# A change to a kernel

A Trainium2 kernel in raw Bass. Each change is traced through the code before it is run; then its result is given, and at the end why.

## The inputs

From the reference program:

~~~python
D_MODEL = 1024
BATCH = 1
SEQ = 512
DEPTH = 1
N_META = 16
ATT_HEADS = 8
ATT_KV_HEADS = 2
ATT_HEAD_DIM = 64
ATT_REP = ATT_HEADS // ATT_KV_HEADS
WINDOW = 128
BLOCK = 128
GLA_HEADS = 4
GLA_DK = 64
GLA_DV = 128
GLA_RANK = 16
GLA_TAU = 16.0
GLA_CHUNK = 64
N_DIR = 2
ATT_WIDTH = ATT_HEADS * ATT_HEAD_DIM
ATT_KV_WIDTH = ATT_KV_HEADS * ATT_HEAD_DIM
GLA_QK_WIDTH = GLA_HEADS * GLA_DK
GLA_WIDTH = GLA_HEADS * GLA_DV
MIX_WIDTH = ATT_WIDTH + GLA_WIDTH
PROJ_WIDTHS = (ATT_WIDTH, ATT_KV_WIDTH, ATT_KV_WIDTH, GLA_QK_WIDTH, GLA_QK_WIDTH, GLA_WIDTH, GLA_WIDTH, N_DIR * GLA_RANK)
IN_WIDTH = sum(PROJ_WIDTHS)
SPLIT_POINTS = tuple(int(v) for v in np.cumsum(PROJ_WIDTHS)[:-1])
D_FF = 2816
LN_EPS = 1e-5
DN_ALPHA = (2.0 * DEPTH) ** 0.25
DN_BETA = (8.0 * DEPTH) ** -0.25
kernel_name = "hymba_swa_gla_macaron_deepnorm_encoder"
_drawn_inputs = setup_inputs
def setup_inputs(seed: int = 0) -> dict:
    key = jax.random.key(seed)
    ks = jax.random.split(key, 24)
    nrm = jax.random.normal
    f32 = jnp.float32
    def gain(k, shape):
        return 1.0 + 0.02 * nrm(k, shape, f32)
    def small(k, shape, s=0.02):
        return s * nrm(k, shape, f32)
    return {
        'x': nrm(ks[0], (BATCH, SEQ, D_MODEL), f32),
        'meta_tokens': nrm(ks[1], (N_META, D_MODEL), f32),
        'ln_in_g': gain(ks[2], (D_MODEL,)),
        'ln_in_b': small(ks[3], (D_MODEL,)),
        'ffn1_ln_g': gain(ks[4], (DEPTH, D_MODEL)),
        'ffn1_ln_b': small(ks[5], (DEPTH, D_MODEL)),
        'ffn1_w_gate': nrm(ks[6], (DEPTH, D_MODEL, D_FF), f32) * D_MODEL ** -0.5,
        'ffn1_w_up': nrm(ks[7], (DEPTH, D_MODEL, D_FF), f32) * D_MODEL ** -0.5,
        'ffn1_w_down': nrm(ks[8], (DEPTH, D_FF, D_MODEL), f32) * (D_FF ** -0.5 * DN_BETA),
        'w_in': nrm(ks[9], (DEPTH, D_MODEL, IN_WIDTH), f32) * D_MODEL ** -0.5,
        'attn_sink': small(ks[10], (DEPTH, ATT_HEADS), 0.5),
        'gla_gate_w2': nrm(ks[11], (DEPTH, N_DIR, GLA_RANK, GLA_QK_WIDTH), f32) * GLA_RANK ** -0.5,
        'gla_gate_b': small(ks[12], (DEPTH, N_DIR, GLA_QK_WIDTH), 0.1),
        'gla_norm_g': gain(ks[13], (DEPTH, GLA_DV)),
        'w_out': nrm(ks[14], (DEPTH, MIX_WIDTH, D_MODEL), f32) * (MIX_WIDTH ** -0.5 * DN_BETA),
        'mix_ln_g': gain(ks[15], (DEPTH, D_MODEL)),
        'mix_ln_b': small(ks[16], (DEPTH, D_MODEL)),
        'ffn2_w_gate': nrm(ks[17], (DEPTH, D_MODEL, D_FF), f32) * D_MODEL ** -0.5,
        'ffn2_w_up': nrm(ks[18], (DEPTH, D_MODEL, D_FF), f32) * D_MODEL ** -0.5,
        'ffn2_w_down': nrm(ks[19], (DEPTH, D_FF, D_MODEL), f32) * (D_FF ** -0.5 * DN_BETA),
        'ffn2_ln_g': gain(ks[20], (DEPTH, D_MODEL)),
        'ffn2_ln_b': small(ks[21], (DEPTH, D_MODEL)),
    }
def setup_inputs(seed=0):
    import zlib
    import numpy as np
    out = dict(_drawn_inputs(seed))
    spreads = {}
    factors = {'attn_sink': 25.626,
     'gla_gate_b': 6.229,
     'gla_norm_g': 23.912,
     'mix_ln_g': 2.828,
     'mix_ln_b': 2.817,
     'ffn2_ln_g': 8.71,
     'ffn2_ln_b': 8.111}
    for name, (base, spread) in spreads.items():
        noise = np.random.default_rng([zlib.crc32(name.encode()), seed]).standard_normal(out[name].shape)
        drawn = base * np.exp(spread * noise) if base else spread * noise
        out[name] = __import__('jax').numpy.asarray(drawn.astype(out[name].dtype))
    for name, factor in factors.items():
        out[name] = (out[name] * factor).astype(out[name].dtype)
    return out
~~~

## The kernel

This version passes the check below. Parts that the changes do not touch are left out, as marked.

~~~python
import itertools
from contextlib import ExitStack
import numpy as np
import concourse.bass as bass
from concourse import mybir
F32 = mybir.dt.float32
F16 = mybir.dt.float16
I32 = mybir.dt.int32
ALU = mybir.AluOpType
ACT = mybir.ActivationFunctionType
AX = mybir.AxisListType
LARGEST = bass.bass_isa.ReduceOp.max
P = 128
D_MODEL, SEQ, N_META = 1024, 512, 16
T = SEQ + N_META
HALF = T // 2
KD = D_MODEL // P
D_FF = 2816
KF = D_FF // P
HEADS, GROUPS, DH = 8, 2, 64
REP = HEADS // GROUPS
WINDOW = BLOCK = 128
NB = SEQ // BLOCK
G_HEADS, DK, DV, RANK, TAU = 4, 64, 128, 16, 16.0
N_DIR = 2
PAIRS = G_HEADS * DK // P
CH = 88
NCH = T // CH
# ... lines 29 to 34 left out
KEYS = T + 1
S_MID = N_META + 1 + 3 * BLOCK
S_END = N_META + 1 + 2 * BLOCK
C_G = [0, 16, 32, 48]
C_B = [8, 24, 40, 56]
C_NORM = 64
C_GATE = 65
C_SINK = 69
N_PAR = C_SINK + HEADS
N_GU, N_DN = KF, KD
IN_COLS = [N_DIR * RANK + 2 * P] + [2 * P] * 8
N_IN, N_OUT = len(IN_COLS), KD // 2
GU = [0, N_GU + N_DN + N_IN + N_OUT]
DN = [GU[0] + N_GU, GU[1] + N_GU]
IN0 = DN[0] + N_DN
OUT0 = IN0 + N_IN
GU_COLS = 2 * KD * P
# ... lines 52 to 58 stand in the diff
EXP_TOP = 14
XF_GU, XF_IN, XF_INQ, XF_FOUND = [0, 2], 1, 3, 4
KF_A = KF - 3
HID, HID_B, MIX = [0, 3], [1, 4], 2
N_FOUND = 5
N_XF = XF_FOUND + N_FOUND
N_SUM = KD - 2
HI_STEPS = [5, 7, 11, 15]
LO_STEPS = [3, 5, 5, 9, 9, 15]
NORM_SUMS = [0, 2]
NORM_STEPS = 6
# ... lines 70 to 76 stand in the diff
            return ctx.enter_context(nc.sbuf_tensor(name, shape, dt))
        def sem(name):
            return ctx.enter_context(nc.semaphore(name))
        PS = ctx.enter_context(nc.psum_tensor("PS", [P, 8, 512], F32))
        H = sb("H", [P, KD, T])
        X = sb("X", [P, KD, T])
        xs = sb("xs", [P, 2, KD, T], F16)
        stage = sb("stage", [P, 2, SLOT])
        wsp = sb("wsp", [P, 2, 2, SLOT], F16)
        big = sb("big", [P, (KF + 2) * T])
        hid = big[:, :].rearrange("p (m t) -> p m t", m=KF + 2)
        hid_s = big[:, :].bitcast(F16).rearrange("p (m s t) -> p m s t", m=KF + 2, s=2)
        tmp_a = sb("tmp_a", [P, 2, T])
# ... lines 90 to 105 left out
        xscale = sb("xscale", [P, 3])
        xinv = sb("xinv", [P, N_XF])
        par_s = sb("par_s", [P, 48])
# ... lines 109 to 117 left out
        ones = sb("ones", [P, P])
        ones_dv = sb("ones_dv", [P, P])
        eps = sb("eps", [P, 2])
        par = sb("par", [P, N_PAR])
        ident = sb("ident", [P, P])
        masks = sb("masks", [CH, N_DIR, CH])
        reset = sb("reset", [P, T])
        w2 = sb("w2", [N_DIR * RANK, N_DIR, PAIRS * P])
        rel = sb("rel", [P, S_MID + S_END])
        head = sb("head", [P, REP + HEADS])
        sinks = sb("sinks", [P, HEADS])
# ... lines 129 to 134 stand in the diff
        def part(pool, shape):
            buf, start, size = pools[pool]
            n = int(np.prod(shape[1:]))
            pools[pool][1] += n
            assert start + n <= size, (pool, start, n, size)
            ap = buf[0:shape[0], start:start + n]
            if len(shape) == 2:
                return ap
            names = "abcd"[:len(shape) - 1]
            return ap.rearrange(f"p ({' '.join(names)}) -> p {' '.join(names)}",
                                **{n: s for n, s in zip(names, shape[1:])})
        mix = part("big", [P, KD, T])
# ... lines 147 to 170 left out
        pools["big"][1] = mark_gv
        PT = [part(pool, [P, GROUPS, 4, REP * BLOCK]) for pool in ("X", "big")]
        rel_1 = part("arena", [P, S_MID + S_END])
        rels = (rel, rel_1)
        gO = mix[:, REP:KD, :]
        pools["X"][1] = 0
        o_squares, o_rms = [[part(pool, [P, 2, T]) for pool in ("X", "arena")] for _ in range(2)]
        scores = tmp_a[:, :, :].rearrange("p a t -> p (a t)")[:, 0:2 * 402]
        scores2 = tmp_b[:, :, :].rearrange("p a t -> p (a t)")[:, 0:2 * 402]
        N_UNIT = NB * REP
        smin = sb("smin", [P, 2 * N_UNIT])
        ssum = sb("ssum", [P, 2 * N_UNIT])
# ... lines 183 to 189 stand in the diff
        ready0 = sem("ready0")
        x_summed = sem("x_summed")
        mean_ready = sem("mean_ready")
        centred = sem("centred")
        squared = sem("squared")
        sq_added = sem("sq_added")
        std_ready = sem("std_ready")
        rstd_ready = sem("rstd_ready")
        normed = sem("normed")
        warmed = sem("warmed")
        h_ready = sem("h_ready")
# ... lines 201 to 211 left out
        b_step = sem("b_step")
# ... lines 213 to 218 left out
        x_hi = sem("x_hi")
        x_ready = sem("x_ready")
# ... lines 221 to 230 left out
        res_half = sem("res_half")
        res_done = sem("res_done")
# ... lines 233 to 281 left out
        def pair(bank, rows=P):
# ... lines 283 to 285 left out
        def tokens(late, ap):
# ... lines 287 to 291 left out
        Z = N_DIR * RANK
# ... lines 293 to 306 left out
        def chunk(ap, c):
# ... lines 308 to 313 left out
        def token_half(L, h):
            if L < 2:
                return slice(h * HALF, (h + 1) * HALF)
            return slice(N_META + h * SEQ // 2, N_META + (h + 1) * SEQ // 2)
        def ln_bank(L, square, h):
            return 4 * square + (h if L < 2 else 2 * h + 1)
        def ln_width(L):
            return HALF if L < 2 else SEQ // 2
# ... lines 322 to 332 stand in the diff
        @block.sync
        def _(sp):
            def load_gu(f, m, slot):
                sp.dma_start(stage[:, slot, 0:KD * P], gate[f][m]).then_inc(w_loaded[slot], 16)
                sp.dma_start(stage[:, slot, KD * P:GU_COLS], up[f][m]).then_inc(w_loaded[slot], 16)
            def load_halves(src, slot, cols):
# ... lines 339 to 351 stand in the diff
                        load_gu(f, 2 * i + 2 + t, (GU[f] + t) % 2)
                with sp.Fori(0, N_DN // 2) as i:
                    for t in range(2):
                        sp.wait_ge(w_ready, DN[f] - 1 + t + 2 * i)
                        load_halves(down[f][2 * i + t], (DN[f] + t) % 2, DN_COLS)
                if f == 0:
                    for n in range(N_IN):
                        sp.wait_ge(w_ready, IN0 + n - 1)
                        load_halves(w_in[n], (IN0 + n) % 2, KD * IN_COLS[n])
                    for n in range(N_OUT):
# ... lines 362 to 368 stand in the diff
        def _(pe):
            def sum_tiles(L):
                pe.wait_ge(x_summed, sums_before(L) + N_SUM)
                for h in range(2):
# ... lines 373 to 391 stand in the diff
                def products(g, k, wp, xp, h):
                    w = wsp[:, slot, wp, (g * KD + k) * P:(g * KD + k + 1) * P]
                    if h is None:
                        dst, x = acc(1, 4 * s + 2 * g), tokens(1, xs[:, xp, k, :])
                    else:
# ... lines 397 to 403 stand in the diff
                            for h in [None] if f else range(2):
                                mm = products(g, k, wp, xp, h)
                else:
                    for g, k in itertools.product(range(2), range(KD)):
                        for wp, xp in PRODUCTS:
                            for h in [None] if f else range(2):
                                mm = products(g, k, wp, xp, h)
                mm.then_inc(gu_ready, 1)
            def res_tile(late, r, s, w, src, kt, k_sem=None, k0=0, norm=None, split_at=None, before_b=None):
                pe.wait_ge(res_done, r + 1)
                for k in range(kt):
                    if norm is not None and k == kt - 3:
                        sum_tiles(norm)
                    if k == split_at:
                        mm.then_inc(res_ready, 1)
                        if before_b is not None:
                            pe.wait_ge(*before_b)
                    if k_sem is not None:
                        pe.wait_ge(k_sem, k0 + k + 1)
                    b = split_at is not None and k >= split_at
                    for wp, xp in PRODUCTS:
                        for h in [None] if late else range(2):
                            dst = acc(1, 4 * b + 2 * s) if late else PS[:, 4 * b + 2 * s + h, 0:HALF]
                            x = tokens(1, src(xp, k)) if late else src(xp, k)[:, h * HALF:(h + 1) * HALF]
                            mm = nc.tensor.matmul(dst, w(wp, k), x, start=k in (0, split_at) and wp + xp == 0,
                                                  stop=k + 1 in (kt, split_at) and xp == 1)
                mm.then_inc(res_ready if split_at is None else res_ready_b, 1)
# ... lines 431 to 449 left out
            def first_proj_tiles():
                pe.wait_ge(w_ready, IN0 + 1)
                for k, n in itertools.product(range(KD), range(2)):
                    kind, _, c, col = TILES[n]
                    m = Z if kind == "z" else P
                    for wp, xp in PRODUCTS:
                        if n == 0 and wp == 0:
                            pe.wait_ge((x_hi, x_ready)[xp], ln_tile(1, k) + 1)
# ... lines 458 to 688 left out
            def att_transposes(u):
                n, j = UNITS[u]
                _, blocks = unit_keys(n)
                for g in range(GROUPS):
# ... lines 693 to 701 left out
                    for b, lo in enumerate([0] + [SINK_COL + 1 + BLOCK * b for b in range(len(blocks))]):
                        mm = nc.tensor.transpose(PS[:, 4 + i % 3, b * P:(b + 1) * P], p[:, lo:lo + P], ident[:, :])
                    mm.then_inc(pt_ready, 1)
            def att_values(n, part):
# ... lines 706 to 714 left out
                for i in range(2) if part == 0 else range(2, len(keys)):
                    rows = BLOCK if keys[i] else N_META
                    for g in range(GROUPS):
                        mm = nc.tensor.matmul(PS[DH * g:DH * (g + 1), 7, 0:cols], av[0:rows, keys[i], DH * g:DH * (g + 1)],
                                              PT[n % 2][0:rows, g, i, 0:cols], start=i == 0, stop=i == len(keys) - 1)
                if part:
                    mm.then_inc(att_ready, 1)
            def out_part(n, gla):
                c = OUT0 + n // 2
                if gla:
                    pe.wait_ge(w_ready, c + 1)
                    pe.wait_ge(res_done, KD + n + 1)
# ... lines 727 to 730 left out
                for k in range(REP, KD) if gla else range(REP):
# ... lines 732 to 735 left out
                    for wp, xp in PRODUCTS:
                        w = w_view(c % 2, wp, KD, 2 * P)[:, k, P * (n % 2):P * (n % 2 + 1)]
                        mm = nc.tensor.matmul(acc(1, 2 * (n % 2)), w, tokens(1, xs[:, xp, k, :]),
                                              start=gla and k == REP and wp + xp == 0, stop=not gla and k == REP - 1 and xp == 1)
                if not gla:
                    mm.then_inc(res_ready, 1)
# ... lines 742 to 748 stand in the diff
            att_scores(0)
            att_scores(1)
            for u in range(len(UNITS)):
                att_transposes(u)
# ... lines 753 to 765 left out
                out_part(n, False)
            layer_norm(2)
            ffn(1)
            layer_norm(3)
# ... lines 770 to 803 stand in the diff
                                         bias=par[:, C_B[L] + k:C_B[L] + k + 1]).then_inc(h_ready, 1)
            def split_hi(c, slot, cols):
                act.wait_ge(w_scale, 4 * c + 3)
                nc.scalar.activation(wsp[:, slot, 0, 0:cols], stage[:, slot, 0:cols], ACT.Copy,
                                     scale=wscale[:, slot:slot + 1]).then_inc(w_hi, 1)
            def silu_tile(c, slot, m, s, f):
                act.wait_ge(gu_ready, KF * f + m + 1)
                act.wait_ge(out_scale, c + 1)
                nc.scalar.activation(tokens(f, tmp_a[:, s, :]), acc(f, 4 * s), ACT.Silu,
                                     scale=oscale[:, slot:slot + 1]).then_inc(silu_ready, 1)
            def ffn(f):
# ... lines 815 to 824 left out
                def hidden_hi(first, last):
                    for m in range(first, last):
# ... lines 827 to 832 left out
                        nc.scalar.activation(hid_s[:, m, 0, ln_cols(2 * f)], hid[:, m + 2, ln_cols(2 * f)], ACT.Copy,
                                             scale=hscale[:, i:i + 1]).then_inc(hs_hi, 1)
# ... lines 835 to 992 left out
            def norm_squares(j):
                act.wait_ge(o_done, NCH * (j + 1))
                for a in range(2):
                    nc.scalar.activation(o_squares[j][:, a, N_META:T], gO[:, 2 * j + a, N_META:T], ACT.Square).then_inc(o_sq, 1)
            def norm_root(h):
                j, a = divmod(h, 2)
                act.wait_ge(o_ssum, h + 1)
                nc.scalar.activation(o_rms[j][:, a, N_META:T], PS[:, 6 + a, 0:SEQ], ACT.Sqrt,
                                     bias=eps[:, 0:1]).then_inc(o_std, 1)
            def att_exp(u):
                cols = unit_cols(u)
                for g in range(GROUPS):
# ... lines 1005 to 1007 left out
                    nc.scalar.activation(p, p, ACT.Exp, scale=-1.0, bias=smin[:, i:i + 1],
                                         accum_out=ssum[:, i:i + 1]).then_inc(p_exp, 1)
            def att_copy(u):
# ... lines 1011 to 1016 left out
                for g in range(GROUPS):
                    act.wait_ge(pt_ready, 2 * u + g + 1)
                    nc.scalar.activation(PT[n % 2][:, g, 0:k, j * P:(j + 1) * P],
                                         PS[:, 4 + (2 * u + g) % 3, 0:k * P].rearrange("p (k n) -> p k n", n=P), ACT.Copy).then_inc(pt_out, 1)
            def block_cols(n):
                return slice(N_META + n * BLOCK, N_META + (n + 1) * BLOCK)
            def att_out_hi(n):
                act.wait_ge(att_ready, n + 1)
                act.wait_ge(h_step, 4 * MIX + 3)
                nc.scalar.activation(xs[:, 0, 0:REP, block_cols(n)], PS[:, 7, :].rearrange("p (r m) -> p r m", r=REP), ACT.Copy,
                                     scale=hscale[:, MIX:MIX + 1]).then_inc(att_hi, 1)
            def gla_out_hi(h):
                act.wait_ge(o_final, h + 1)
# ... lines 1030 to 1037 stand in the diff
            act.dma_start(rel[:, :], rel_in).then_inc(const_loaded, 16)
            act.dma_start(head[:, :], head_in).then_inc(const_loaded, 16)
            ffn(0)
            layer_norm(1, (IN0 + 1, (IN0 + 1) % 2, KD * 2 * P))
            mixer_projections()
# ... lines 1043 to 1054 left out
            for n in range(N_OUT):
# ... lines 1056 to 1058 left out
                split_hi(c, c % 2, OUT_COLS if n < N_OUT - 1 else GU_COLS)
            layer_norm(2, (GU[1] + 1, (GU[1] + 1) % 2, GU_COLS))
            ffn(1)
            layer_norm(3)
        @block.vector
        def _(dve):
            def add_tile(L, n):
                dve.wait_ge(res_done, 2 + KD * (L - 1) + n + 1)
                if n > 1:
                    dve.wait_ge(x_summed, sums_before(L) + n - 1)
# ... lines 1069 to 1094 stand in the diff
                    if k >= 2 and L < 3:
                        split_lo(k - 2)
                if L < 3:
                    split_lo(KD - 2)
                    split_lo(KD - 1)
            def scale_of(largest, e, neg, scale, inv, signal, at):
                nc.vector.tensor_scalar(e, largest.bitcast(I32), EXP_MASK, None, ALU.bitwise_and).then_inc(signal, 1)
                dve.wait_ge(signal, at + 1)
                nc.vector.tensor_scalar(neg, e, (EXP_TOP + 1) * EXP_ONE, -1.0, ALU.max, ALU.mult).then_inc(signal, 1)
                dve.wait_ge(signal, at + 2)
                nc.vector.tensor_scalar(scale.bitcast(I32), neg, (2 * 127 + EXP_TOP) * EXP_ONE, None, ALU.add).then_inc(signal, 1)
                nc.vector.tensor_scalar(inv.bitcast(I32), neg, -1.0, -EXP_TOP * EXP_ONE, ALU.mult, ALU.add).then_inc(signal, 1)
# ... lines 1107 to 1109 left out
            def chunk_max(c, slot, half_c, cols, tile=None, f=0):
                one = slice(slot, slot + 1)
                if tile is not None:
                    dve.wait_ge(hid_done, 2 + KF * f + tile + 1)
                dve.wait_ge(w_loaded[slot], 32 * half_c + 32)
                nc.vector.tensor_reduce(cmax[:, one], stage[:, slot, 0:cols], AX.X, ALU.max,
                                        apply_absolute_value=True).then_inc(w_max, 1)
                if tile is not None:
                    hidden_max(f, tile)
# ... lines 1119 to 1121 left out
            def chunk_scale(c, slot, xf=None, used=None):
                one = slice(slot, slot + 1)
                dve.wait_ge(w_all, c + 1)
                scale_of(call[:, one], cexp[:, one], cneg[:, one], wscale[:, one], winv[:, one], w_scale, 4 * c)
                if used is not None:
                    dve.wait_ge(proj_done, used)
                if xf is not None:
                    out_scale_of(c, slot, xf)
            def chunk_lo(c, slot, cols):
                one = slice(slot, slot + 1)
                dve.wait_ge(w_hi, c + 1)
                nc.vector.scalar_tensor_tensor(wsp[:, slot, 1, 0:cols], stage[:, slot, 0:cols], wscale[:, one],
                                               wsp[:, slot, 0, 0:cols], ALU.mult, ALU.subtract).then_inc(w_ready, 1)
            def out_scale_of(c, slot, xf):
                dve.wait_ge(w_scale, 4 * c + 4)
                nc.vector.tensor_tensor(oscale[:, slot:slot + 1], winv[:, slot:slot + 1], xinv[:, xf:xf + 1],
                                        ALU.mult).then_inc(out_scale, 1)
            def hidden_tile(m, slot, s, f):
                dve.wait_ge(silu_ready, KF * f + m + 1)
                nc.vector.scalar_tensor_tensor(tokens(f, hid[:, m + 2, :]), acc(f, 4 * s + 2), oscale[:, slot:slot + 1],
                                               tokens(f, tmp_a[:, s, :]), ALU.mult, ALU.mult).then_inc(hid_done, 1)
            def residual_tile(n, s, r, slot, L, r_b=None):
                last = n == KD - 1
                dve.wait_ge(res_ready, r + 1)
                late = L > 1
                def add(bank, scale, to):
# ... lines 1148 to 1459 left out
            def att_max(u):
# ... lines 1461 to 1465 left out
                for g in range(GROUPS):
# ... lines 1467 to 1469 left out
                    bias, slope = rels[g][:, start:start + cols], slopes()[h]
# ... lines 1471 to 1475 left out
                    nc.vector.tensor_tensor_reduce(out=score_buf(i)[:, 0:cols], in0=PS[:, 2 * (u % 2) + g, 0:cols], in1=bias, scale=-slope,
                                                   scalar=-NEG, op0=ALU.add, op1=ALU.min,
                                                   accum_out=smin[:, i:i + 1]).then_inc(s_max, 1)
            def att_norm(u):
                for g in range(GROUPS):
                    i = 2 * u + g
                    dve.wait_ge(p_exp, i + 1)
                    nc.vector.reciprocal(srec[:, i:i + 1], ssum[:, i:i + 1]).then_inc(p_rec, 1)
                for g in range(GROUPS):
# ... lines 1485 to 1487 left out
                    nc.vector.tensor_scalar(p, p, srec[:, i:i + 1], None, ALU.mult).then_inc(p_norm, 1)
            def att_out_lo(n):
                t = slice(N_META + n * BLOCK, N_META + (n + 1) * BLOCK)
                dve.wait_ge(att_hi, n + 1)
                nc.vector.scalar_tensor_tensor(xs[:, 1, 0:REP, t], PS[:, 7, :].rearrange("p (r m) -> p r m", r=REP),
                                               hscale[:, MIX:MIX + 1], xs[:, 0, 0:REP, t], ALU.mult, ALU.subtract).then_inc(m_ready, 1)
            def gla_out_lo(h):
                dve.wait_ge(o_hi, h + 1)
                nc.vector.scalar_tensor_tensor(xs[:, 1, REP + h, N_META:T], gO[:, h, N_META:T], hscale[:, MIX:MIX + 1],
                                               xs[:, 0, REP + h, N_META:T], ALU.mult, ALU.subtract).then_inc(o_lo, 1)
            def layer_norm_scales():
                dve.wait_ge(par_loaded, 16)
# ... lines 1500 to 1503 left out
                nc.vector.scalar_tensor_tensor(bound[:, :], gain_bias[:, :, 0], D_MODEL ** 0.5, gain_bias[:, :, 1],
                                               ALU.mult, ALU.add).then_inc(b_step, 1)
                dve.wait_ge(b_step, 1)
                scale_of(bound[:, :], bexp[:, :], bneg[:, :], xscale[:, :], xinv[:, 0:3], b_step, 1)
                dve.wait_ge(b_step, 5)
                nc.vector.tensor_scalar(xinv[:, XF_INQ:XF_INQ + 1], xinv[:, XF_IN:XF_IN + 1], DH ** -0.5, None,
                                        ALU.mult).then_inc(b_step, 1)
                for L in range(3):
                    nc.vector.tensor_scalar(par_s[:, 16 * L:16 * L + 16], par[:, 16 * L:16 * L + 16], xscale[:, L:L + 1], None,
                                            ALU.mult).then_inc(b_step, 1)
                dve.wait_ge(b_step, B_STEPS)
# ... lines 1515 to 1532 stand in the diff
            mixer_projections()
            dve.wait_ge(o_done, PAIRS * NCH)
            nc.vector.tensor_copy(rel_1[:, :], rel[:, :]).then_inc(rel_copied, 1)
            att_max(0)
# ... lines 1537 to 1554 left out
            for n in range(N_OUT):
                c = OUT0 + n
                out_scale_of(c, c % 2, XF_FOUND + MIX)
                last = n == N_OUT - 1
# ... lines 1559 to 1572 left out
        def _(pool):
            nc.gpsimd.memset(ones[:, :], 1.0 / D_MODEL).then_inc(ready0, 1)
            nc.gpsimd.memset(ones_dv[:, :], 1.0 / DV).then_inc(ready0, 1)
            nc.gpsimd.memset(eps[:, 0:1], EPS).then_inc(ready0, 1)
            nc.gpsimd.memset(eps[:, 1:2], EPS / ALPHA ** 2).then_inc(ready0, 1)
            nc.gpsimd.memset(kT[:, SINK_COL:SINK_COL + 1], 0.0).then_inc(ready0, 1)
            nc.gpsimd.memset(mmax[:, G_HEADS + 1:G_HEADS + 2], 0.0).then_inc(ready0, 1)
# ... lines 1580 to 1587 left out
            pool.wait_ge(ready0, 6)
            nc.gpsimd.partition_all_reduce(warm[:, 0:1], ones[:, 0:1], P, LARGEST).then_inc(warmed, 1)
# ... lines 1590 to 1601 left out
def shape_constants():
# ... lines 1603 to 1606 left out
    rel = np.concatenate([zeros, band, zeros, band[:, BLOCK:]], 1)
    half = np.arange(P)[:, None] // DH
    head = np.zeros((P, REP + HEADS), np.float32)
# ... lines 1610 to 1612 left out
    masks = np.stack([s <= t, s > t], 1).astype(np.float32)
    reset = np.ones((P, T), np.float32)
    reset[:, ::CH] = 0.0
    return {"rel": rel, "head": head,
            "ident": np.eye(P, dtype=np.float32), "masks": masks, "reset": reset}
def lay_out(x, meta_tokens, ln_in_g, ln_in_b, ffn1_ln_g, ffn1_ln_b, ffn1_w_gate, ffn1_w_up, ffn1_w_down,
            w_in, attn_sink, gla_gate_w2, gla_gate_b, gla_norm_g, w_out, mix_ln_g, mix_ln_b,
            ffn2_w_gate, ffn2_w_up, ffn2_w_down, ffn2_ln_g, ffn2_ln_b):
    def kcols(w):
        return w.reshape(-1, P, w.shape[1]).transpose(1, 0, 2)
    def chunks(w, cols):
# ... lines 1624 to 1631 stand in the diff
    cols.append(np.broadcast_to(attn_sink.reshape(1, HEADS), (P, HEADS)))
    arrays["params"] = np.concatenate(cols, 1)
    w2 = np.zeros((N_DIR * RANK, N_DIR, PAIRS * P), gla_gate_w2.dtype)
    for d in range(N_DIR):
        w2[d * RANK:(d + 1) * RANK, d] = gla_gate_w2[0, d]
    arrays["w2"] = w2
    for f, (g, u, dn) in enumerate([(ffn1_w_gate, ffn1_w_up, ffn1_w_down), (ffn2_w_gate, ffn2_w_up, ffn2_w_down)]):
        arrays[f"gate{f}"] = chunks(g[0], P)
        arrays[f"up{f}"] = chunks(u[0], P)
        arrays[f"down{f}"] = chunks(dn[0], P)
    at = np.cumsum([0, HEADS * DH, GROUPS * DH, GROUPS * DH, G_HEADS * DK, G_HEADS * DK, G_HEADS * DV, G_HEADS * DV,
# ... lines 1643 to 1647 left out
    for n, ws in enumerate(groups):
        arrays[f"w_in{n}"] = kcols(np.concatenate(ws, 1)).reshape(P, -1)
    wo = w_out[0]
    att = wo[:HEADS * DH].reshape(GROUPS, REP, DH, D_MODEL).transpose(1, 0, 2, 3).reshape(-1, D_MODEL)
    arrays["w_out"] = chunks(np.concatenate([att, wo[HEADS * DH:]], 0), 2 * P)
    return arrays
def kernel(**inputs):
    import concourse.bacc as bacc
    from concourse.bass_utils import run_bass_kernel_spmd
    arrays = lay_out(**{k: np.asarray(v) for k, v in inputs.items()})
    arrays.update(shape_constants())
    arrays = {k: np.ascontiguousarray(v) for k, v in arrays.items()}
# ... lines 1660 to 1666 stand in the diff
    y = r.results[0]["out_T"]
    return np.ascontiguousarray(y.reshape(D_MODEL, SEQ).T.reshape(1, SEQ, D_MODEL))
~~~

## The check

Each version is built for the chip and then run in the instruction-level simulator with its race detector on. The run must end, and the outputs must be finite and agree with the reference within bounds. A version can fail by a data race, a semaphore race, a deadlock, NaN or inf, wrong values, a read of memory that it has not written, or a refusal by the build. The simulator fills memory that was never written with NaN and refuses most reads of bytes that still belong to an earlier tile.

## Change 1, to the kernel above

~~~diff
--- before.py
+++ after.py
@@ -52,7 +52,8 @@
 DN_COLS = KF * P
 OUT_COLS = KD * 2 * P
 SLOT = DN_COLS
-N_CONST = 6
+N_CONST = 5
+N_TOK = SEQ // P
 PRODUCTS = ((0, 0), (1, 0), (0, 1))
 EXP_MASK = 0x7F800000
 EXP_ONE = float(1 << 23)
@@ -70,7 +71,7 @@
 B_STEPS = 9
 def slopes():
     return [2.0 ** (-8.0 * (i + 1) / HEADS) for i in range(HEADS)]
-def build(nc, xT, params, rel_in, head_in, ident_in, masks_in, reset_in, w2_in,
+def build(nc, x_in, meta_in, params, rel_in, head_in, ident_in, masks_in, reset_in, w2_in,
           gate, up, down, w_in, w_out, out):
     with ExitStack() as ctx:
         def sb(name, shape, dt=F32):
@@ -129,6 +130,7 @@
         qscale = sb("qscale", [P, REP])
         credit = sb("credit", [1, 6])
         warm = sb("warm", [P, 2])
+        tok_stat = sb("tok_stat", [P, 4, N_TOK + 1])
         arena = sb("arena", [P, 9616])
         pools = {"big": [big, 0, (KF + 2) * T], "arena": [arena, 0, 9616],
                  "X": [X[:, :, :].rearrange("p k t -> p (k t)"), 0, KD * T]}
@@ -183,7 +185,39 @@
         srec = sb("srec", [P, 2 * N_UNIT])
         def score_buf(n):
             return (scores, scores2)[n // 2 % 2].rearrange("p (a t) -> p a t", a=2)[:, n % 2, :]
-        x_loaded = [sem(f"x_loaded{i}") for i in range(2)]
+        x_tok = X[:, :, :].rearrange("p k t -> p (k t)")[:, 0:N_TOK * D_MODEL].rearrange("p (i d) -> p i d", i=N_TOK)
+        meta_x, meta_ones = tmp_a[:, 0, 0:P], tmp_a[:, 0, P:2 * P]
+        tok_scratch = big[:, 0:(N_TOK + 2) * D_MODEL].rearrange("p (i d) -> p i d", d=D_MODEL)
+        def tok(q, i):
+            return tok_stat[:, q, i:i + 1]
+        SUM, MEAN, VAR, ROOT = range(4)
+        META = N_TOK
+        x_loaded = [sem(f"x_loaded{i}") for i in range(N_TOK)]
+        meta_loaded = sem("meta_loaded")
+        ident_loaded = sem("ident_loaded")
+        tok_sum = sem("tok_sum")
+        tok_sum_2 = sem("tok_sum_2")
+        tok_mean = sem("tok_mean")
+        tok_sq = sem("tok_sq")
+        tok_std = sem("tok_std")
+        tok_rstd = sem("tok_rstd")
+        tok_normed = sem("tok_normed")
+        tok_turned = sem("tok_turned")
+        h_in = sem("h_in")
+        h_in_v = sem("h_in_v")
+        meta_sum = sem("meta_sum")
+        meta_avg = sem("meta_avg")
+        meta_mean = sem("meta_mean")
+        meta_sq = sem("meta_sq")
+        meta_var = sem("meta_var")
+        meta_std = sem("meta_std")
+        meta_rstd = sem("meta_rstd")
+        meta_normed = sem("meta_normed")
+        meta_turned = sem("meta_turned")
+        meta_gain = sem("meta_gain")
+        meta_h = sem("meta_h")
+        meta_hi = sem("meta_hi")
+        meta_lo = sem("meta_lo")
         par_loaded = sem("par_loaded")
         const_loaded = sem("const_loaded")
         w_loaded = [sem(f"w_loaded{i}") for i in range(2)]
@@ -322,11 +356,13 @@
         def ln_cols(L):
             return slice(0 if L < 2 else N_META, T)
         def ln_step(L, h, k):
-            return 2 * KD * L + KD * h + k
+            return 2 * KD * (L - 1) + KD * h + k
         def ln_tile(L, k):
             return KD * L + k
+        def ln_late(L, k):
+            return KD * (L - 1) + k
         def sums_before(L):
-            return 2 + N_SUM * (L - 1) if L else 0
+            return N_SUM * (L - 1)
         x_sum = rstd
         squares = tmp_b[:, :, :].rearrange("p a (h c) -> p (a h) c", h=2)
         block = ctx.enter_context(nc.Block())
@@ -339,13 +375,16 @@
                 h = cols // 2
                 sp.dma_start(stage[:, slot, 0:h], src[:, 0:h]).then_inc(w_loaded[slot], 16)
                 sp.dma_start(stage[:, slot, h:cols], src[:, h:cols]).then_inc(w_loaded[slot], 16)
-            for h in range(2):
-                sp.dma_start(X[:, :, token_half(0, h)], xT[h].rearrange("p (k t) -> p k t", k=KD)).then_inc(x_loaded[h], 16)
+            for i in range(N_TOK):
+                sp.dma_start(x_tok[:, i, :], x_in[i]).then_inc(x_loaded[i], 16)
+                if i == 1:
+                    load_gu(0, 0, 0)
+            load_gu(0, 1, 1)
             for f in range(2):
                 for m in range(2):
                     if f:
                         sp.wait_ge(w_ready, GU[f] + m - 1)
-                    load_gu(f, m, (GU[f] + m) % 2)
+                        load_gu(f, m, (GU[f] + m) % 2)
                 with sp.Fori(0, (N_GU - 2) // 2) as i:
                     for t in range(2):
                         sp.wait_ge(w_ready, GU[f] + 1 + t + 2 * i)
@@ -362,7 +401,7 @@
                         sp.wait_ge(w_ready, OUT0 + n - 1)
                         load_halves(w_out[n], (OUT0 + n) % 2, OUT_COLS)
             for k in range(KD):
-                sp.wait_ge(h_ready, ln_tile(3, k) + 1)
+                sp.wait_ge(h_ready, ln_late(3, k) + 1)
                 sp.dma_start(out[k], H[:, k, N_META:T]).then_inc(out_done, 16)
             sp.wait_ge(out_done, 16 * KD)
         @block.tensor
@@ -373,19 +412,37 @@
                     nc.tensor.matmul(PS[:, ln_bank(L, 0, h), 0:ln_width(L)], ones[:, :], x_sum[:, token_half(L, h)], start=True, stop=False)
             def layer_norm(L):
                 for h in range(2):
-                    if L:
-                        pe.wait_ge(*((res_half, L) if h == 0 else (res_done, 2 + KD * L)))
-                        last = X[:, KD - 1, token_half(L, h)]
-                    else:
-                        pe.wait_ge(x_summed, h + 1)
-                        last = x_sum[:, token_half(L, h)]
-                    nc.tensor.matmul(PS[:, ln_bank(L, 0, h), 0:ln_width(L)], ones[:, :], last, start=L == 0, stop=True).then_inc(mean_ready, 1)
+                    pe.wait_ge(*((res_half, L) if h == 0 else (res_done, 2 + KD * L)))
+                    nc.tensor.matmul(PS[:, ln_bank(L, 0, h), 0:ln_width(L)], ones[:, :], X[:, KD - 1, token_half(L, h)],
+                                     start=False, stop=True).then_inc(mean_ready, 1)
                 for h in range(2):
                     for k in range(KD):
                         n = ln_step(L, h, k)
                         pe.wait_ge(squared, n + 1)
                         nc.tensor.matmul(PS[:, ln_bank(L, 1, h), 0:ln_width(L)], ones[:, :], squares[:, n % 4, 0:ln_width(L)],
                                          start=k == 0, stop=k == KD - 1).then_inc(sq_added, 1)
+            def turn(k, i):
+                return nc.tensor.transpose(PS[:, 4 + k % 4, P * i:P * (i + 1)], x_tok[:, i, P * k:P * (k + 1)], ident[:, :])
+            def start_tokens():
+                pe.wait_ge(meta_sum, 1)
+                nc.tensor.matmul(PS[:, 3, P:P + 1], meta_ones, tok(SUM, META), start=True, stop=True).then_inc(meta_avg, 1)
+                pe.wait_ge(meta_sq, 1)
+                nc.tensor.matmul(PS[:, 3, P + 1:P + 2], meta_ones, tok(VAR, META), start=True, stop=True).then_inc(meta_var, 1)
+                pe.wait_ge(ident_loaded, 16)
+                for i in range(N_TOK):
+                    pe.wait_ge(tok_normed, i + 1)
+                    for k in range(4):
+                        mm = turn(k, i)
+                        if i == N_TOK - 1:
+                            mm.then_inc(tok_turned, 1)
+                    if i == 1:
+                        pe.wait_ge(meta_normed, 1)
+                        nc.tensor.transpose(PS[:, 3, 0:P], meta_x, ident[:, :]).then_inc(meta_turned, 1)
+            def turn_late(k):
+                pe.wait_ge(x_ready, k - 3)
+                for i in range(N_TOK):
+                    mm = turn(k, i)
+                mm.then_inc(tok_turned, 1)
             def gu_tile(c, slot, m, s, f, first=False):
                 pe.wait_ge(w_ready, c + 1)
                 pe.wait_ge(hid_done, KF * f + m + 1)
@@ -397,7 +454,11 @@
                         dst, x = acc_half(f, 4 * s + 2 * g, h), xs[:, xp, k, token_half(2 * f, h)]
                     return nc.tensor.matmul(dst, w, x, start=k == 0 and wp + xp == 0, stop=k == KD - 1 and xp == 1)
                 if first:
+                    if f == 0:
+                        pe.wait_ge(meta_lo, 1)
                     for k, g in itertools.product(range(KD), range(2)):
+                        if f == 0 and g == 1 and k >= 1 and k + 3 < KD:
+                            turn_late(k + 3)
                         for wp, xp in PRODUCTS:
                             if g == 0 and wp == 0:
                                 pe.wait_ge((x_hi, x_ready)[xp], ln_tile(2 * f, k) + 1)
@@ -742,7 +803,7 @@
             for s in (hid_done, res_done, proj_done):
                 pe.wait_ge(s, 2)
             pe.wait_ge(ready0, 6)
-            layer_norm(0)
+            start_tokens()
             ffn(0)
             layer_norm(1)
             mixer_projections()
@@ -770,34 +831,67 @@
         @block.scalar
         def _(act):
             act.dma_start(par[:, :], params).then_inc(par_loaded, 16)
+            act.dma_start(tmp_a[:, 0, 0:2 * P], meta_in).then_inc(meta_loaded, 16)
+            act.dma_start(ident[:, :], ident_in).then_inc(ident_loaded, 16)
             def square(L, h, k):
                 n = ln_step(L, h, k)
                 act.wait_ge(centred, n + 1)
                 if n >= 4:
                     act.wait_ge(sq_added, n - 3)
                 nc.scalar.activation(squares[:, n % 4, 0:ln_width(L)], X[:, k, token_half(L, h)], ACT.Square).then_inc(squared, 1)
-            def layer_norm(L, chunk=None, chunk_0=None):
-                if L == 0:
-                    act.wait_ge(par_loaded, 16)
-                    act.wait_ge(ready0, 6)
+            def tok_square(i):
+                act.wait_ge(tok_mean, i + 1)
+                nc.scalar.activation(tok_scratch[:, i, :], x_tok[:, i, :], ACT.Square, bias=tok(MEAN, i),
+                                     accum_out=tok(VAR, i)).then_inc(tok_sq, 1)
+            def tok_root(i):
+                act.wait_ge(tok_sq, i + 1)
+                nc.scalar.activation(tok(ROOT, i), tok(VAR, i), ACT.Sqrt, bias=eps[:, 0:1],
+                                     scale=1.0 / D_MODEL).then_inc(tok_std, 1)
+            def start_tokens():
+                act.wait_ge(ready0, 6)
+                nc.scalar.activation(warm[:, 1:2], eps[:, 0:1], ACT.Sqrt).then_inc(warmed, 1)
+                act.wait_ge(meta_mean, 1)
+                nc.scalar.activation(tok_scratch[:, META, 0:P], meta_x, ACT.Square, bias=tok(MEAN, META),
+                                     accum_out=tok(VAR, META)).then_inc(meta_sq, 1)
+                tok_square(0)
+                tok_root(0)
+                act.wait_ge(meta_var, 1)
+                nc.scalar.activation(tok(ROOT, META), PS[:, 3, P + 1:P + 2], ACT.Sqrt, bias=eps[:, 0:1]).then_inc(meta_std, 1)
+                tok_square(1)
+                tok_root(1)
+                act.wait_ge(x_loaded[2], 16)
+                nc.scalar.activation(tok_scratch[:, N_TOK + 1, :], x_tok[:, 2, :], ACT.Copy, accum_out=tok(SUM, 2)).then_inc(tok_sum_2, 1)
+                tok_square(2)
+                tok_root(2)
+                split_hi(0, 0, GU_COLS)
+                tok_square(3)
+                tok_root(3)
+                act.wait_ge(meta_h, 1)
+                nc.scalar.activation(xs[:, 0, :, 0:N_META], H[:, :, 0:N_META], ACT.Copy, scale=xscale[:, 0:1]).then_inc(meta_hi, 1)
+                for k in range(KD):
+                    if k == 5:
+                        split_hi(GU[0] + 1, 1, GU_COLS)
+                    x = PS[:, 4 + k % 4, 0:SEQ]
+                    act.wait_ge(tok_turned, k + 1)
+                    nc.scalar.activation(xs[:, 0, k, N_META:T], x, ACT.Identity, scale=par_s[:, C_G[0] + k:C_G[0] + k + 1],
+                                         bias=par_s[:, C_B[0] + k:C_B[0] + k + 1]).then_inc(x_hi, 1)
+                    if k % 2 == 0:
+                        nc.scalar.activation(H[:, k, N_META:T], x, ACT.Identity, scale=par[:, C_G[0] + k:C_G[0] + k + 1],
+                                             bias=par[:, C_B[0] + k:C_B[0] + k + 1]).then_inc(h_in, 1)
+            def layer_norm(L, chunk=None):
                 for h in range(2):
                     for k in range(KD):
                         square(L, h, k)
-                    if h == 0 and chunk_0 is not None:
-                        split_hi(*chunk_0)
                     act.wait_ge(sq_added, ln_step(L, h, KD))
-                    e = min(L, 1)
                     nc.scalar.activation(std[:, token_half(L, h)], PS[:, ln_bank(L, 1, h), 0:ln_width(L)], ACT.Sqrt,
-                                         bias=eps[:, e:e + 1]).then_inc(std_ready, 1)
+                                         bias=eps[:, 1:2]).then_inc(std_ready, 1)
                 t = ln_cols(L)
                 for k in range(KD):
                     if chunk is not None and k == KD // 2:
                         split_hi(*chunk)
                     x = X[:, k, t]
-                    act.wait_ge(normed, ln_tile(L, k) + 1)
+                    act.wait_ge(normed, ln_late(L, k) + 1)
                     if L < 3:
-                        if L == 0 and k == 0:
-                            act.wait_ge(b_step, B_STEPS)
                         nc.scalar.activation(xs[:, 0, k, t], x, ACT.Identity, scale=par_s[:, C_G[L] + k:C_G[L] + k + 1],
                                              bias=par_s[:, C_B[L] + k:C_B[L] + k + 1]).then_inc(x_hi, 1)
                     nc.scalar.activation(H[:, k, t], x, ACT.Identity, scale=par[:, C_G[L] + k:C_G[L] + k + 1],
@@ -1030,8 +1124,7 @@
                 act.wait_ge(h_step, 4 * MIX + 3)
                 nc.scalar.activation(xs[:, 0, REP + h, N_META:T], gO[:, h, N_META:T], ACT.Copy,
                                      scale=hscale[:, MIX:MIX + 1]).then_inc(o_hi, 1)
-            layer_norm(0, (GU[0] + 1, 1, GU_COLS), (0, 0, GU_COLS))
-            act.dma_start(ident[:, :], ident_in).then_inc(const_loaded, 16)
+            start_tokens()
             act.dma_start(masks[:, :, :], masks_in).then_inc(const_loaded, 16)
             act.dma_start(reset[:, :], reset_in).then_inc(const_loaded, 16)
             act.dma_start(w2[:, :, :], w2_in).then_inc(const_loaded, 16)
@@ -1069,26 +1162,25 @@
                 t = ln_cols(L)
                 nc.vector.tensor_tensor(x_sum[:, t], X[:, 0, t] if n == 1 else x_sum[:, t], X[:, n, t], ALU.add).then_inc(x_summed, 1)
             def centre(L, h):
-                dve.wait_ge(mean_ready, 2 * L + h + 1)
+                dve.wait_ge(mean_ready, 2 * (L - 1) + h + 1)
                 for k in range(KD):
                     x = X[:, k, token_half(L, h)]
                     nc.vector.tensor_tensor(x, x, PS[:, ln_bank(L, 0, h), 0:ln_width(L)], ALU.subtract).then_inc(centred, 1)
             def layer_norm(L, chunk=None):
-                if L:
-                    for h in range(2):
-                        centre(L, h)
+                for h in range(2):
+                    centre(L, h)
                 if chunk is not None:
                     chunk_scale(*chunk)
                 t = ln_cols(L)
                 def split_lo(k):
-                    dve.wait_ge(h_ready, ln_tile(L, k) + 1)
+                    dve.wait_ge(h_ready, ln_late(L, k) + 1)
                     nc.vector.scalar_tensor_tensor(xs[:, 1, k, t], H[:, k, t], xscale[:, L:L + 1],
                                                    xs[:, 0, k, t], ALU.mult, ALU.subtract).then_inc(x_ready, 1)
                 for h in range(2):
                     half = token_half(L, h)
-                    dve.wait_ge(std_ready, 2 * L + h + 1)
+                    dve.wait_ge(std_ready, 2 * (L - 1) + h + 1)
                     nc.vector.reciprocal(rstd[:, half], std[:, half]).then_inc(rstd_ready, 1)
-                dve.wait_ge(rstd_ready, 2 * L + 2)
+                dve.wait_ge(rstd_ready, 2 * L)
                 for k in range(KD):
                     dve.wait_ge(centred, ln_step(L, 1, k) + 1)
                     nc.vector.tensor_tensor(X[:, k, t], X[:, k, t], rstd[:, t], ALU.mult).then_inc(normed, 1)
@@ -1515,18 +1607,72 @@
             def sink_columns():
                 dve.wait_ge(const_loaded, 16 * N_CONST)
                 nc.vector.tensor_tensor(sinks[:, :], par[:, C_SINK:C_SINK + HEADS], head[:, REP:REP + HEADS], ALU.mult).then_inc(sinks_done, 1)
-            for h in range(2):
-                dve.wait_ge(x_loaded[h], 16)
-                nc.vector.tensor_reduce(x_sum[:, token_half(0, h)], X[:, :, token_half(0, h)].rearrange("p k t -> p t k"), AX.X,
-                                        ALU.add).then_inc(x_summed, 1)
+            def tok_total(i):
+                dve.wait_ge(x_loaded[i], 16)
+                nc.vector.tensor_reduce(tok(SUM, i), x_tok[:, i, :], AX.X, ALU.add).then_inc(tok_sum, 1)
+            def tok_minus_mean(i, signal, at):
+                dve.wait_ge(signal, at)
+                nc.vector.tensor_scalar(tok(MEAN, i), tok(SUM, i), -1.0 / D_MODEL, None, ALU.mult).then_inc(tok_mean, 1)
+            def tok_norm(i):
+                dve.wait_ge(tok_std, i + 1)
+                nc.vector.reciprocal(tok(ROOT, i), tok(ROOT, i)).then_inc(tok_rstd, 1)
+                dve.wait_ge(tok_rstd, i + 1)
+                nc.vector.tensor_scalar(x_tok[:, i, :], x_tok[:, i, :], tok(MEAN, i), tok(ROOT, i),
+                                        ALU.add, ALU.mult).then_inc(tok_normed, 1)
+            def meta_norm():
+                dve.wait_ge(meta_std, 1)
+                nc.vector.reciprocal(tok(ROOT, META), tok(ROOT, META)).then_inc(meta_rstd, 1)
+                dve.wait_ge(meta_rstd, 1)
+                nc.vector.tensor_scalar(meta_x, meta_x, tok(MEAN, META), tok(ROOT, META), ALU.add, ALU.mult).then_inc(meta_normed, 1)
+            def meta_affine():
+                shape = [P, KD, N_META]
+                h = H[:, :, 0:N_META]
+                dve.wait_ge(meta_turned, 1)
+                nc.vector.tensor_tensor(h, PS[:, 3, 0:P].rearrange("p (t k) -> p k t", k=KD),
+                                        par[:, C_G[0]:C_G[0] + KD].unsqueeze(2).to_broadcast(shape), ALU.mult).then_inc(meta_gain, 1)
+                dve.wait_ge(meta_gain, 1)
+                nc.vector.tensor_tensor(h, h, par[:, C_B[0]:C_B[0] + KD].unsqueeze(2).to_broadcast(shape), ALU.add).then_inc(meta_h, 1)
+            def tok_affine(k):
+                if k % 2:
+                    dve.wait_ge(tok_turned, k + 1)
+                    nc.vector.tensor_scalar(H[:, k, N_META:T], PS[:, 4 + k % 4, 0:SEQ], par[:, C_G[0] + k:C_G[0] + k + 1],
+                                            par[:, C_B[0] + k:C_B[0] + k + 1], ALU.mult, ALU.add).then_inc(h_in_v, 1)
+            def tok_lo(k):
+                dve.wait_ge(x_hi, k + 1)
+                dve.wait_ge(h_in_v if k % 2 else h_in, k // 2 + 1)
+                nc.vector.scalar_tensor_tensor(xs[:, 1, k, N_META:T], H[:, k, N_META:T], xscale[:, 0:1], xs[:, 0, k, N_META:T],
+                                               ALU.mult, ALU.subtract).then_inc(x_ready, 1)
             layer_norm_scales()
-            centre(0, 0)
+            dve.wait_ge(meta_loaded, 16)
+            nc.vector.tensor_reduce(tok(SUM, META), meta_x, AX.X, ALU.add).then_inc(meta_sum, 1)
+            tok_total(0)
+            tok_minus_mean(0, tok_sum, 1)
+            dve.wait_ge(meta_avg, 1)
+            nc.vector.tensor_scalar(tok(MEAN, META), PS[:, 3, P:P + 1], -1.0, None, ALU.mult).then_inc(meta_mean, 1)
+            tok_total(1)
+            tok_minus_mean(1, tok_sum, 2)
+            tok_norm(0)
+            meta_norm()
+            tok_norm(1)
             chunk_max(0, 0, 0, GU_COLS)
-            centre(0, 1)
+            tok_minus_mean(2, tok_sum_2, 1)
+            tok_total(3)
+            tok_minus_mean(3, tok_sum, 3)
             chunk_scale(0, 0, XF_GU[0])
-            chunk_max(1, 1, 0, GU_COLS)
+            meta_affine()
+            tok_norm(2)
             chunk_lo(0, 0, GU_COLS)
-            layer_norm(0, (1, 1, XF_GU[0]))
+            tok_norm(3)
+            dve.wait_ge(meta_hi, 1)
+            nc.vector.scalar_tensor_tensor(xs[:, 1, :, 0:N_META], H[:, :, 0:N_META], xscale[:, 0:1], xs[:, 0, :, 0:N_META],
+                                           ALU.mult, ALU.subtract).then_inc(meta_lo, 1)
+            for k in range(KD):
+                tok_affine(k)
+                tok_lo(k)
+                if k == 1:
+                    chunk_max(1, 1, 0, GU_COLS)
+                if k == 3:
+                    chunk_scale(1, 1, XF_GU[0])
             ffn(0)
             chunk_max(IN0 + 1, (IN0 + 1) % 2, (IN0 + 1) // 2, KD * 2 * P)
             layer_norm(1, (IN0 + 1, (IN0 + 1) % 2, XF_INQ))
@@ -1624,8 +1770,9 @@
         k = kcols(w)
         n = w.shape[1] // cols
         return k.reshape(P, -1, n, cols).transpose(2, 0, 1, 3).reshape(n, P, -1)
-    tokens = np.concatenate([meta_tokens, x[0]], 0)
-    arrays = {"xT": kcols(tokens.T).reshape(P, KD, 2, HALF).transpose(2, 0, 1, 3).reshape(2, P, -1)}
+    segment = np.arange(P) // KD
+    block_mean = (segment[:, None] == segment[None, :]).astype(np.float32) / D_MODEL
+    arrays = {"x": x[0].reshape(N_TOK, P, D_MODEL), "meta": np.concatenate([meta_tokens.reshape(P, P), block_mean], 1)}
     cols = [v.reshape(KD, P).T for v in (ln_in_g, ln_in_b, ffn1_ln_g, ffn1_ln_b, mix_ln_g, mix_ln_b, ffn2_ln_g, ffn2_ln_b)]
     cols.append(gla_norm_g.reshape(DV, 1))
     cols.append(gla_gate_b.reshape(N_DIR * PAIRS, P).T)
@@ -1660,7 +1807,7 @@
     nc = bacc.Bacc("TRN2", target_bir_lowering=False, num_devices=1)
     ap = {k: nc.dram_tensor(f"in_{k}", v.shape, F32, kind="ExternalInput").ap() for k, v in arrays.items()}
     out = nc.dram_tensor("out_T", (KD, P, SEQ), F32, kind="ExternalOutput").ap()
-    build(nc, ap["xT"], ap["params"], ap["rel"], ap["head"], ap["ident"], ap["masks"],
+    build(nc, ap["x"], ap["meta"], ap["params"], ap["rel"], ap["head"], ap["ident"], ap["masks"],
           ap["reset"], ap["w2"], [ap["gate0"], ap["gate1"]], [ap["up0"], ap["up1"]], [ap["down0"], ap["down1"]],
           [ap[f"w_in{n}"] for n in range(N_IN)], ap["w_out"], out)
     r = run_bass_kernel_spmd(nc, [{f"in_{k}": v for k, v in arrays.items()}], core_ids=[0])
~~~

### Trace

1. Inventory, in diff order.
 - `N_CONST` goes 6 to 5 and `N_TOK` = 4. `build` takes `x_in` and `meta_in`.
 - `tok_stat` is [128,4,5] fp32, 80 bytes per partition.
 - `x_tok` views X, `meta_x`/`meta_ones` view `tmp_a`, and `tok_scratch` views `big`. About 25 semaphores are added.
 - `ln_step`, `ln_late` and `sums_before` drop the L=0 share.
 - SP loads four token tiles and hoists `load_gu(0,0,0)` and `load_gu(0,1,1)`.
 - PE gets `turn`, `start_tokens` and `turn_late` (banks 3 to 7). `gu_tile` waits `meta_lo`.
 - ACT loads `meta_in` and `ident`, and gets its own `start_tokens`.
 - DVE gets the `tok_*` and `meta_*` helpers and a new opening order.
 - The host lays out `x` and `meta`.

2. Views. `x_tok` covers 4·1024 = 4096 of X's 8·528 = 4224 elements. `tok_scratch` covers 6·1024 = 6144 of 24·528 = 12672. `meta_x` and `meta_ones` take columns 0:256 of 528. All are in bounds. 80 bytes of growth needs no space sum.

3. Loads and counts. Tiles 0 and 1 go first, then weight chunk 0 (slot 0), tiles 2 and 3, then chunk 1 (slot 1). The old loads are now under `if f:`, so each slot gets 32 once, matching `32 * half_c + 32` with half_c = 0. Each token tile has its own `x_loaded[i]`, so no two DMAs share a count. Constants left on `const_loaded` are rel, head, masks, reset and w2: 5. PE waits `ident_loaded` itself before its first transpose.

4. Meta arithmetic. `meta_tokens.reshape(P, P)` puts token t, block k at partition 8t+k. `block_mean` is symmetric and 1/1024 within a token, so the matmul of SUM gives the token mean on all eight partitions. MEAN is its negative. Square with that bias accumulates per partition, and the second matmul gives the variance. The transpose puts (t k) on the free axis, and "p (t k) -> p k t" matches H[:, k, t]. `par[:, 0:8]` and `par[:, 8:16]` are gain and bias per k. The values agree.

5. Bank 3. PE writes column 128, then `meta_avg`. DVE reads it and raises `meta_mean`. ACT squares and raises `meta_sq`, on which PE waits before writing column 129. ACT reads 129 after `meta_var` and raises `meta_std`; DVE normalises and raises `meta_normed`; only then does PE transpose into 0:128. DVE reads under `meta_turned`. The first gate/up tile (s=0, banks 0 to 3) waits `meta_lo`, later on DVE than that read. Each handover is ordered.

6. Token statistics. `tok_sum` is raised for i = 0, 1, 3, giving 1, 2, 3; the waits are 1, 2 and 3. Tile 2 uses `tok_sum_2`. `tok_mean` rises in order 0, 1, 2, 3, and `tok_square(i)` waits i+1. `tok_root` waits `tok_sq`. `tok_norm` waits `tok_std`, then `tok_rstd` after the reciprocal, so the same-engine read-after-write that the Trainium skill's VectorE page warns of is covered. DVE's own MEAN write reaches `tok_norm` through `tok_mean`, ACT and `tok_std`. The formula (x − mean)·1/sqrt(sum/1024 + EPS) is right.

7. Deadlock before the tile loop? DVE needs `meta_avg` (PE, after `meta_sum`), then `tok_std` 1 and `meta_std` (ACT after `meta_var`), then `tok_std` 2. ACT's `tok_square(2)` needs `tok_mean` 3, raised after `tok_sum_2`, which ACT raises earlier. `split_hi(0)` needs `w_scale` 3, from `chunk_scale(0)`, which needs nothing later from ACT. `meta_affine` needs PE's transpose after tile 1. `chunk_lo(0)` needs `w_hi` 1, raised before `tok_square(3)`. `meta_hi` follows `meta_h`. No cycle.

8. The k loop. `tok_turned` is 4 after tile 3. PE at k=0 needs `x_hi` 1 and `x_ready` 1. At k=1, g=1 it issues `turn_late(4)` waiting `x_ready` 1, which follows `x_hi` 1 and `h_in` 1, both readers of bank 4. `turn_late(5)` at k=2 waits `x_ready` 2: readers of bank 5 were ACT (`x_hi` 2) and DVE (`h_in_v` 1). `turn_late(7)` at k=4 waits 4, and raises `tok_turned` to 8. ACT at k=5 waits `w_scale` 7, from `chunk_scale(1,...)` after `tok_lo(3)`, which needs only `x_hi` 4. PE at k=4 needs `x_ready` 5, and tile 4 was turned at k=1. It advances.

9. Do ACT and DVE read one bank together? For odd k, `x_hi` reads bank 4+k%4 on ACT and `tok_affine(k)` reads the same bank on DVE, both only after `tok_turned` k+1. For k=1 ACT can start once `h_in` 1 is issued, while DVE starts after `tok_lo(0)`. Nothing orders them. The Trainium skill's PSUM page counts ScalarE-read against VectorE-read on one bank and quadrant as a collision. The data itself is not contended, since neither access writes. Whether the checker counts two reads is not settled by the printed lines, so this stays an open hazard.

10. Banks 4 to 7 for gate/up tile 1. It needs `w_ready` 2. The printed opening holds only `chunk_lo(0)`, and `split_hi(1)` is raised at k=5, so `chunk_lo(1)` lies in DVE's `ffn`, after `tok_lo(7)`. Tile 0 also waits `x_ready` 8. All token reads are done.

11. Aliases later. `silu_tile` writes `tmp_a` after `gu_ready`, behind PE's last read of meta. `hidden_tile` writes `big` after `silu_ready`, behind ACT's scratch writes. Residual writes to X follow `res_ready`, behind `turn_late(7)`. None overlaps a live reader.

12. Removed waits. ACT's `par_loaded` and `b_step` waits are gone. ACT's first reads of `xscale`, `par_s` and `par` follow `meta_h`, on DVE after `wait_ge(b_step, B_STEPS)` and `par_loaded`. `ready0` is still waited before `eps`.

13. Shifted counts. For L=1: `centred`, `squared` and `sq_added` start at 0; `mean_ready` waits 1 and 2; `std_ready` 1 and 2; `rstd_ready` 2; `normed` and `h_ready` start at 1; `x_summed` base 0, total 6. For L=3 `h_ready` asks 17 to 24, and three layers supply 24. `x_hi` and `x_ready` keep `ln_tile`, with 8 raised at the start. Other `h_ready` users, if any, are in omitted lines.

14. `warmed` is now raised by ACT too, on `warm[:, 1:2]`, while Pool writes column 0. No printed wait uses `warmed`; Pool's later lines are left out. Copy and Square with an accumulator output are legal ScalarE forms, and `tok_stat` columns are written before being read.

15. Weighing. Values, counts and waits all close. The possible failure is the paired ACT/DVE read of banks 5 and 7 in step 9, a B if reads against reads are reported. The riskiest new write is `turn_late` into a bank just read, closed by `pe.wait_ge(x_ready, k - 3)`. The forecast is a pass, with step 9 the main doubt.

Verdict before the run: it passes the check (chance of passing: 68 in 100).

### Result

The version failed with a data race.

~~~text
PsumBankConflict: PSUM bank conflict (core 0): DVE READ(PS) and the earlier Activation READ(PS) both use PSUM bank 5, partitions 0-31, and nothing orders them: the earlier instruction is Activation instruction #20 and engine DVE is only synchronized with Activation instructions through #19.
Prior Instruction I-4126 : ACT Activation wait:S[tok_turned]>=2 out=[dt.float16@xs_set+544:[[8448, 128], [1, 512]]] in=[dt.float32@PS_set+2560:[[4096, 128], [1, 512]], dt.float32@par_s_set+9:[[48, 128], [1, 1]], dt.float32@par_s_set+1:[[48, 128], [1, 1]], 0] func=ActivationFunctionType.Identity  update:S[x_hi]++1
Current Instruction I-5088 : DVE TensorScalarPtr wait:S[tok_turned]>=2 out=[dt.float32@H_set+544:[[4224, 128], [1, 512]]] in=[dt.float32@PS_set+2560:[[4096, 128], [1, 512]], dt.float32@par_set+1:[[77, 128], [1, 1]], dt.float32@par_set+9:[[77, 128], [1, 1]]] op0=AluOpType.mult reverse0=False op1=AluOpType.add reverse1=False apply_transpose=False is_tensor_scalar_addr=False is_scalar_tensor_tensor=False is_tensor_tensor_scan=False negate_second_output=False  update:S[h_in_v]++1
~~~

## Trying a fix

Step 9 found this fault. The message's bank 5 is its k=1: Activation instruction #20 is the `x_hi` read, I-5088 is `tok_affine(1)`, and both wait only `tok_turned` >= 2. The repair must order DVE after ACT; k=3, 5 and 7 share the slip and the mending line.

~~~diff
--- before.py
+++ after.py
@@ -1636,4 +1636,5 @@
                 if k % 2:
                     dve.wait_ge(tok_turned, k + 1)
+                    dve.wait_ge(x_hi, k + 1)
                     nc.vector.tensor_scalar(H[:, k, N_META:T], PS[:, 4 + k % 4, 0:SEQ], par[:, C_G[0] + k:C_G[0] + k + 1],
                                             par[:, C_B[0] + k:C_B[0] + k + 1], ALU.mult, ALU.add).then_inc(h_in_v, 1)
~~~

ACT raises `x_hi` to k+1 when its read of that bank ends, so every odd k is ordered. The next ACT read of the bank follows `turn_late`, which waits `x_ready` after `h_in_v`. `tok_lo(k)` already waits for the same count, so no new cycle or increment arises. The remaining risk is a later fault hidden by this one, such as a left-out user of `warmed` or of `h_ready`. Chance of passing: 85 in 100.

The patched version passed the check.

The pass confirms that ordering DVE's read after ACT's ends the conflict; the patched version was not run on a chip. The patch cures the fault and gives up the overlap of the two reads. "The next ACT read of the bank follows `turn_late`" holds for k=1 and 3; after k=5 and 7 no `turn_late` follows. The new wait makes the `tok_turned` wait above it redundant. ACT could wait for `h_in_v` instead, so "The repair must order DVE after ACT" is too strong: either order ends the conflict.

## Why change 1 failed

The Trainium skill's PSUM page gives the rule: two different engines that access one bank and quadrant at the same time collide, reads against reads included. A signal from PE orders each reader after the writes and leaves the two readers unordered.

Before the change, this stage's ACT and DVE normalised and scaled `X` in SBUF, where two reads do not collide, and `ln_bank` put their PSUM reads in different banks.

A run on a chip would be harmed if the reads overlap: that page measures ScalarE-read with VectorE-read raising `PSUM_COLLISION`, with mostly wrong data in the colliding readers.

The trace in hindsight. Step 9 found the pair, the bank and the missing order, and cited the page, then left it "an open hazard" because "Whether the checker counts two reads is not settled by the printed lines". The message settles that: the checker counts two reads by different engines. The cited page counts them as a collision on the chip, so the two lines waiting for the same `tok_turned` count were already reason to expect a failure.

Its remark "The data itself is not contended, since neither access writes" is false on that page: colliding readers mostly get wrong data. Its "DVE starts after `tok_lo(0)`" was right and gives the message's #19.

Step 15 named this read as the main doubt and should have forecast a failure from it. Its "Values, counts and waits all close" is false, since the wait between the two readers is missing. Step 8's claim that `x_ready` covers bank 5's readers before `turn_late(5)` holds, but that wait orders PE after the readers, never the readers with each other. The pass of the patched version means that the check found no second fault behind this one.

To carry over. When a change lets two of TensorE, ScalarE and VectorE access one PSUM bank and quadrant, look for waits that order the two accesses, directly or through another engine. A TensorE signal that both readers wait for does not order them, and two reads by different engines conflict just as a read and a write do.
